# A change to a kernel

A Trainium2 kernel in raw Bass. Each change is traced through the code before it is run; then its result is given, and at the end why.

## The inputs

From the reference program:

~~~python
D_MODEL = 1024
BATCH = 1
SEQ = 256
DEPTH = 1
D_MIX = D_MODEL
ATTN_WIDTH = D_MIX // 2
CONV_WIDTH = D_MIX - ATTN_WIDTH
N_HEADS = 8
HEAD_DIM = ATTN_WIDTH // N_HEADS
CONV_KERNEL = 31
MOBA_BLOCK = 256
MOBA_TOPK = 3
Q_CHUNK = 64
ROPE_THETA = 10000.0
D_FF = -(-8 * D_MODEL // (3 * 256)) * 256
EPS = 1e-6
D_IN = 3 * ATTN_WIDTH + 2 * CONV_WIDTH
DEPTH_2 = 2
CHUNK = 64
Q_BLOCK = 128
N_MIXERS = 2
N_HEADS_2 = 16
HEAD_DIM_2 = 64
D_ATT = N_HEADS_2 * HEAD_DIM_2
SSM_GROUP = 16
D_SSM = D_MODEL
N_GROUPS = D_SSM // SSM_GROUP
STATE = 64
_FF_RAW = -(-8 * D_MODEL // 3)
D_FF_2 = -(-_FF_RAW // 256) * 256
N_FOX = (DEPTH_2 + 1) // 2
N_S5 = DEPTH_2 // 2
DT_MIN = 1e-3
DT_MAX = 1e-1
_drawn_inputs = setup_inputs
def setup_inputs(seed=0):
    out = dict(first_inputs(seed))
    for name, value in second_inputs(seed + 1).items():
        if name != "x":
            out[name + "_2"] = value
    return out
def setup_inputs(seed=0):
    import zlib
    import numpy as np
    out = dict(_drawn_inputs(seed))
    spreads = {}
    factors = {'norm1_g': 3.243,
     'glu_b': 3.31,
     'q_norm_g': 8.0,
     'k_norm_g': 8.0,
     'conv_ln_g': 3.288,
     'conv_ln_b': 3.356,
     'norm2_g': 2.704,
     'fox_q_gain_2': 4.9,
     'fox_k_gain_2': 4.862,
     's5_lam_re_2': 200.0,
     'mix_post_gain_2': 12.055,
     'ffn_pre_gain_2': 7.476,
     'ffn_post_gain_2': 42.208,
     's5_log_dt_2': 54.784,
     's5_lam_im_2': 50.032,
     's5_b_re_2': 64.0,
     's5_b_im_2': 64.0,
     's5_c_re_2': 64.0,
     's5_c_im_2': 64.0}
    for name, (base, spread) in spreads.items():
        noise = np.random.default_rng([zlib.crc32(name.encode()), seed]).standard_normal(out[name].shape)
        drawn = base * np.exp(spread * noise) if base else spread * noise
        out[name] = jnp.asarray(drawn.astype(out[name].dtype))
    for name, factor in factors.items():
        out[name] = (out[name] * factor).astype(out[name].dtype)
    return out
~~~

## The kernel

This version passes the check below. Parts that the changes do not touch are left out, as marked.

~~~python
import math
from contextlib import ExitStack
import numpy as np
import concourse.bass as bass
from concourse import mybir
F32 = mybir.dt.float32
F32R = mybir.dt.float32r
BF16 = mybir.dt.bfloat16
ACT = mybir.ActivationFunctionType
ALU = mybir.AluOpType
AX = mybir.AxisListType
P = 128
TOK = 256
RT = TOK // P
D = 1024
KT = D // P
DFF = 2816
FT = DFF // P
FP = FT // 2
EPS = 1e-6
HD = 64
H1 = 8
H2 = 16
AW = H1 * HD
TAPS = 31
TAPG = 8
WARM = 17
VCOLS = 80
NG = 64
SC = 16
T = 8
NCH = TOK // T
# ... lines 33 to 40 stand in the diff
class Program:
    def __init__(self, nc, ctx, io):
        self.nc, self.ctx, self.io = nc, ctx, io
        self.sems = {}
        self.plan_units()
        self.place()
    KINDS = {
        "nat_ready": (("n1", "ao", "f1", "fp", "fo", "f2", "s", "f3"), 2),
        "transposed": (("n1", "ao", "f1", "fp", "fo", "f2", "s", "f3"), 8),
        "high_ready": (("n1", "ao", "f1", "fp", "fo", "f2", "s", "yg", "f3"), 8),
        "act_ready": (("n1", "ao", "f1", "fp", "fo", "f2", "s", "yg", "f3"), 8),
        "squares": (("n1", "f1", "fp", "pm0", "f2", "pf0", "s", "pm1", "f3", "pf1"), 2),
        "head_sums": (("q", "k", "ln", "blk0", "blk1", "blk2", "blk3"), 1),
        "var": (NORMS, NORM_COUNTS), "rstd": (NORMS, NORM_COUNTS),
        "first": (("o1", "f1", "o2", "f2", "o3", "f3"), 1),
        "x_ready": (("f1", "fp", "pm0", "pf0", "pm1", "pf1"), 2),
        "normed": (("pm0", "pf0", "pm1", "pf1"), 2),
        "sq": (("q", "k", "blk0", "blk1", "blk2", "blk3"), 2),
# ... lines 59 to 81 left out
    def plan_units(self):
        io = self.io
        self.units = []
        self.first = {}
        def rows_by(w, cols, width):
            return w[:, cols:cols + width].rearrange("(k p) c -> p k c", p=P)
        def feature_pairs(name, w, c0, n):
            self.first[name] = len(self.units)
            for i in range(n):
                self.units.append((rows_by(w, c0 + 256 * i, 256), 8))
        def half_k(name, w, c0, blocks):
            self.first[name] = len(self.units)
            for b in range(blocks):
                for hk in range(2):
                    v = w[hk * 512:(hk + 1) * 512, c0 + 512 * b:c0 + 512 * b + 512]
                    self.units.append((v.rearrange("(k p) c -> p k c", p=P), 4))
        def k_pairs(name, w, n):
            self.first[name] = len(self.units)
            for i in range(n):
                self.units.append((w[i * 256:(i + 1) * 256, :].rearrange("(k p) c -> p k c", p=P), 2))
        def ffn(name, wg, wu, wd):
            self.first[name + ".up"] = len(self.units)
            for f in range(FP):
                self.units.append((rows_by(wg, 256 * f, 256), 8))
                self.units.append((rows_by(wu, 256 * f, 256), 8))
            k_pairs(name + ".down", wd, FT // 2)
# ... lines 108 to 114 left out
        fox = io["fox_w_in_2"][0]
        for name, c0 in (("fox", D), ("q0", 0), ("v0", 2 * D), ("k1", D + 512), ("q1", 512), ("v1", 2 * D + 512),
                         ("g0", 3 * D), ("g1", 3 * D + 512)):
            half_k(name, fox, c0, 1)
        k_pairs("o2", io["fox_w_out_2"][0], 4)
        ffn("f2", io["ffn_w_gate_2"][0], io["ffn_w_up_2"][0], io["ffn_w_down_2"][0])
        feature_pairs("s", io["s5_w_in_2"][0], 0, 4)
        feature_pairs("glu", io["s5_w_glu_2"][0], 0, 4)
        k_pairs("o3", io["s5_w_out_2"][0], 4)
        ffn("f3", io["ffn_w_gate_2"][1], io["ffn_w_up_2"][1], io["ffn_w_down_2"][1])
    def place(self):
        nc, ctx = self.nc, self.ctx
        end = nc.sbuf_usable_end
        cur = (nc.sbuf_base + 63) // 64 * 64
        def at(name, shape, dt, offset):
            return nc.alloc_sbuf_tensor_at(name, shape, dt, offset=offset)
        def fixed(name, shape, dt):
            nonlocal cur
            t = at(name, shape, dt, cur)
            self.where[name] = cur
            cur += (int(np.prod(shape[1:])) * (2 if dt == BF16 else 4) + 31) // 32 * 32
            return t
        self.where = {}
        self.x = fixed("x_res", [P, RT, D], F32)
# ... lines 139 to 147 stand in the diff
        self.tri = fixed("tri", [P, P], F32)
        self.swap = fixed("swap", [P, P], F32)
        self.identb = fixed("identb", [P, P], BF16)
        self.maskb = fixed("maskb", [P, P], BF16)
        self.vectors = fixed("vectors", [P, VCOLS + TAPS * 4], F32)
        self.vec, self.taps = self.vectors[:, 0:VCOLS], self.vectors[:, VCOLS:]
        self.mhalf = fixed("mhalf", [P, 16], F32)
        self.halfpi = fixed("halfpi", [P, 1], F32)
        self.zero1 = fixed("zero1", [P, 1], F32)
        self.ss = fixed("ss", [P, 16], F32)
        self.rdiag = fixed("rdiag", [P, RT, P], F32)
        self.rs = fixed("rs", [P, 16], F32)
        self.cosT = fixed("cosT", [P, NG], F32)
        self.sinT = fixed("sinT", [P, NG], F32)
        self.magT = fixed("magT", [P, NG], F32)
        self.qkg = fixed("qkg", [P, 4, HD], F32)
        self.nmax, self.rsum, self.rinv = (fixed(n, [P, RT, H2], F32) for n in ("nmax", "rsum", "rinv"))
        R0 = cur
        class Pen:
            def __init__(s, base, top=end):
                s.cur, s.top = base, top
            def __call__(s, name, shape, dt=F32):
                t = at(name, shape, dt, s.cur)
                self.where[name] = s.cur
# ... lines 172 to 195 left out
        pen = Pen(self.where["postgain0"], self.where["postgain0"] + 8192)
# ... lines 197 to 212 left out
        self.dtaps = at("dtaps", [P, 2 * TAPG, P], F32, self.where["nat"])
        self.sq1 = at("sq1", [P, RT, AW], F32, self.where["csig"])
        self.csq = at("csq", [P, 4, TOK], F32, self.where["csig"])
        self.rope = at("rope", [P, RT, 2, HD], F32, self.where["pt1"] + 2048)
        self.diag = at("diag", [P, 2 * P], F32, self.where["p1"])
        self.rtmp = at("rtmp", [P, AW], F32, self.where["p1"])
        self.rtmp2 = at("rtmp2", [P, AW], F32, self.where["pt1"])
        pen = Pen(R0, P0)
        self.gH, self.gL = pen("gH", [P, FT, TOK], F32R), pen("gL", [P, FT, TOK], F32R)
# ... lines 222 to 235 left out
        self.fT = at("fT", [H2, TOK], F32, self.where["p2"])
# ... lines 237 to 240 left out
        self.CT, self.ST = pen("CT", [P, NG, NCH]), pen("ST", [P, NG, NCH])
        d0 = pen.cur
        self.D0 = pen("D0", [P, NG, NCH])
        self.X33 = at("X33", [P, NG, NCH + 1], F32, d0)
        self.uT = self.nat[:].rearrange("p h (t j c) -> p h t j c", t=T, j=4)
        self.TTab = at("TTab", [P, NG, P], F32, R0)
        self.sgT, self.yoT = (at(n, [P, KT, TOK], F32, R0 + 8192 * i) for i, n in enumerate(("sgT", "yoT")))
        self.yoH, self.yoL = (at(n, [P, KT, TOK], F32R, R0 + 8192 * i) for i, n in ((2, "yoH"), (3, "yoL")))
        self.ygT = at("ygT", [P, KT, TOK], F32, self.where["Uall"])
        self.V = at("Vst", [P, NG, NCH], F32, self.where["actH"])
        self.W = at("Wst", [P, NG, NCH], F32, self.where["actL"])
        self.Ur = at("Ur", [P, 16, T, SC], F32, self.where["actL"])
        self.Vc = at("Vc", [P, 16, P], F32, self.where["actL"])
        self.Ysb = at("Ysb", [P, T, 16, SC], F32, self.where["CT"])
        self.ctmp1 = at("ctmp1", [P, NG, 16], F32, self.where["Uall"])
        self.ctmp2 = at("ctmp2", [P, NG, 16], F32, self.where["Uall"] + 4096)
        self.ps = ctx.enter_context(nc.psum_tensor("ps", [P, 8, 512], F32))
        dr = lambda n, s: nc.dram_tensor(n, s, F32, kind="Internal").ap()
# ... lines 259 to 283 stand in the diff
        s = n0 % RING
        for f in range(2):
            out = self.ps[:, bank, f * TOK:(f + 1) * TOK]
            for i, k in enumerate(order):
                if ready is not None and f == 0:
                    pe.wait_ge(*self.past(ready, i + 1))
                c = k * 256 + f * P
                wh, wl = self.whi[:, s, c:c + P], self.wlo[:, s, c:c + P]
                pe.matmul(out, wh, self.actH[:, k, :], start=(i == 0), stop=False)
                pe.matmul(out, wh, self.actL[:, k, :], start=False, stop=False)
                last = pe.matmul(out, wl, self.actH[:, k, :], start=False, stop=(i == KT - 1))
        last.then_inc(self.used, 1)
    def mm_quarter(self, pe, n0, banks, half, k, ready=None):
        if k == 0:
            pe.wait_ge(self.lo_done, n0 + 1)
        s = n0 % RING
        ka = 4 * half + k
        if ready is not None:
            pe.wait_ge(*self.past(ready, ka + 1))
        wh, wl = self.whi[:, s, k * 512:(k + 1) * 512], self.wlo[:, s, k * 512:(k + 1) * 512]
# ... lines 304 to 309 left out
        if k == 3:
            last.then_inc(self.used, 1)
    def mm_half_k(self, pe, n0, banks, half, ready=None):
        for k in range(4):
            self.mm_quarter(pe, n0, banks, half, k, ready)
    def mm_k_pair(self, pe, n0, base, xh, xl, k0, kn, waits=(), step=1, first=None):
        pe.wait_ge(self.lo_done, n0 + 1)
        s = n0 % RING
        order = [(k, r) for k in range(2) for r in range(RT)] if first is None else \
            [(k, r) for r in range(RT) for k in range(2)]
        for k, r in order:
# ... lines 321 to 324 left out
            w = [[t[:, s, k * 1024 + c * 512:k * 1024 + (c + 1) * 512] for c in range(2)]
                 for t in (self.whi, self.wlo)]
# ... lines 327 to 335 left out
        last.then_inc(self.used, 1)
# ... lines 337 to 363 left out
    def act_turn(self, act, st, banks, n=KT, gain=None):
        for kt in range(n):
            act.wait_ge(*self.past(st + "_transposed", kt + 1))
            g = 1.0 if gain is None else self.vec[:, gain + kt:gain + kt + 1]
            act.activation(self.actH[:, kt, :], self.tp_spot(kt, banks), ACT.Copy, scale=g)\
# ... lines 369 to 383 left out
    def act_norms(self, act, post, pre, base, first, used):
        for r in range(RT):
            ready = self.past(first, 1) if r == 0 else (self.used, used)
# ... lines 387 to 418 left out
    def pe_pair(self, pe, st, n0, a, f0, it=0, f_step=0, ready=None):
# ... lines 420 to 422 left out
        self.mm_features(pe, n0, a, it, ready)
        if f0 > 0:
            pe.wait_ge(*self.past(st + "_prod", f))
        self.mm_features(pe, n0 + 1, a + 1, it)
    def act_pair(self, act, st, n0, a, f0, it=0, f_step=0):
        f = f0 + f_step * it
        act.wait_ge(self.used, n0 + 4 * it + 1)
# ... lines 430 to 432 left out
        self.split_high(act, n0 + 2, it)
        self.split_high(act, n0 + 3, it)
        act.wait_ge(*self.past(st + "_prod", f + 1))
        dst = self.gH[:, bass.ds(2 * f, 2), :] if f_step else self.gH[:, 2 * f:2 * f + 2, :]
        act.activation(dst, self.prod[:].rearrange("p (a b) -> p a b", a=2), ACT.Copy)\
           .then_inc(self.sem(st + "_ghigh"), 1)
    def dve_pair(self, dve, st, n0, a, f0, it=0, f_step=0):
        f = f0 + f_step * it
        self.split_low(dve, n0 + 2, it)
        dve.wait_ge(self.used, n0 + 4 * it + 2)
# ... lines 443 to 447 left out
        self.split_low(dve, n0 + 3, it)
# ... lines 449 to 462 left out
    def pe_ffn(self, pe, st, a, prep=False):
        n = self.first[st + ".up"]
        act_ready = st + "_act_ready"
        self.over_pairs(pe, lambda dn, f0, it, fs: self.pe_pair(
            pe, st, n + dn, a, f0, it, fs, act_ready if dn == 0 else None),
            (lambda b0, it, bs: self.pe_prep(pe, a, b0, it, bs)) if prep else None)
        n = self.first[st + ".down"]
        base = self.ffn_banks(a)[2]
        for i in range(FT // 2):
            if i == 0:
                pe.wait_ge(*self.past(act_ready, KT))
            pe.wait_ge(*self.past(st + "_glow", i + 1))
            self.mm_k_pair(pe, n + i, base, self.gH, self.gL, 2 * i, FT,
                           first=st + "_first" if i == FT // 2 - 1 else None)
            if prep and i % 2 == 1:
                self.pe_prep(pe, a, FP + i // 2)
    def act_ffn(self, act, st, a, prep=False):
        n = self.first[st + ".up"]
        self.over_pairs(act, lambda dn, f0, it, fs: self.act_pair(act, st, n + dn, a, f0, it, fs),
# ... lines 482 to 488 stand in the diff
    def dve_ffn(self, dve, st, a):
# ... lines 490 to 496 stand in the diff
        b = b0 + step * it
        half = b0 // 2 + it if step else b0 // 2
        done = self.sem("prep_pool")
        s = b0 % 2
        if b0 > 0:
            pool.wait_ge(*self.past("prep_kmul", b if b0 == 1 else b - 1))
            pool.wait_ge(*self.past(f"prep_stored{s}", 48 * half + 1))
        g = bass.ds(GB * b, GB) if step else slice(GB * b, GB * b + GB)
        def times(out, f, w, n):
            return pool.tensor_tensor(out, f[:, g, :].unsqueeze(3).to_broadcast([P, GB, n, SC]),
                                      w[:, g, :].unsqueeze(2).to_broadcast([P, GB, n, SC]), ALU.mult)
        if b0 > 0:
            pool.wait_ge(done, 6 * b)
        r, o, t = self.rtb[:, s], self.ob[:, s], self.otmp
        times(r, self.G1, self.BB1, T).then_inc(done, 1)
        times(t[:, :, 0:T, :], self.G2, self.BB2, T).then_inc(done, 1)
        pool.wait_ge(done, 6 * b + 2)
        pool.tensor_tensor(r, r, t[:, :, 0:T, :], ALU.add).then_inc(done, 1)
# ... lines 515 to 519 left out
    def pe_prep(self, pe, a, b0, it=0, step=0):
# ... lines 521 to 535 left out
    def act_prep(self, act, a, b0, it=0, step=0):
# ... lines 537 to 541 left out
        act.activation(self.rsb[:, s], self.ps[:, a + 2, :].rearrange("p (i c) -> p i c", i=GB), ACT.Copy)\
           .then_inc(self.sem("prep_rout"), 1)
        act.wait_ge(*self.past("prep_kmul", b + 1))
        act.activation(self.ksb[:, s, P:2 * P], self.ps[:, a + 3, 0:P], ACT.Copy)\
# ... lines 546 to 635 left out
    def act_heads(self, act, st, dst, heads, banks, first_fill):
        w = dst.shape[0]
        for f in range((heads[1] - heads[0]) // 2):
# ... lines 639 to 641 left out
            act.activation(dst[:, h:h + 2, :], self.ps[0:w, banks[n % 2], :].rearrange("p (h t) -> p h t", h=2),
                           ACT.Copy).then_inc(self.sem(st + "_heads_out"), 1)
# ... lines 644 to 797 left out
def build(nc, io, out):
    with ExitStack() as ctx:
        m = Program(nc, ctx, io)
        sem, ps, first = m.sem, m.ps, m.first
# ... lines 802 to 805 left out
        def _(sp):
            for r in range(RT):
                sp.dma_start(m.x[:, r, :], X_IN[r * P:(r + 1) * P, :]).then_inc(sem(f"x_in{r}"), 16)
            def ffn(st, wg, wu):
                n = first[st + ".up"]
                def pair(n0, c, it):
                    for i, w in enumerate((wg, wu)):
                        v = w[:, bass.ds(c, 256)] if it is not None else w[:, c:c + 256]
                        m.load_unit(sp, n0 + i, v.rearrange("(k p) c -> p k c", p=P), 0 if it is None else it)
                pair(n, 0, None)
                with sp.Fori(0, (FP - 1) // 2) as it:
                    for j in range(2):
                        pair(n + 2 + 2 * j, 256 * (1 + j) + 512 * it, it)
                return n + 2 * FP
            n = 0
            starts = {first["f1.up"]: ("f1", io["w_gate"][0], io["w_up"][0]),
                      first["f2.up"]: ("f2", io["ffn_w_gate_2"][0], io["ffn_w_up_2"][0]),
                      first["f3.up"]: ("f3", io["ffn_w_gate_2"][1], io["ffn_w_up_2"][1])}
            while n < len(m.units):
                if n in starts:
                    n = ffn(*starts[n])
                else:
                    if n == first["o3"] + 1:
                        sp.wait_ge(*m.past("v_done", 4))
                        for t in range(T):
                            sp.dma_start(m.TTab[SC * t:SC * t + SC].rearrange("c (b i) w -> c b i w", i=GB),
                                         m.Kd.rearrange("(i h c) b w -> h c b i w", i=GB, h=2)[
                                             1, :, :, :, P - SC * t:2 * P - SC * t]).then_inc(sem("t_in"), 16)
                    m.load_unit(sp, n, m.units[n][0])
                    n += 1
            for r in range(RT):
                sp.wait_ge(*m.past("pf1_x_ready", r + 1))
                sp.dma_start(out[0, r * P:(r + 1) * P, :], m.x[:, r, :]).then_inc(sem("stored"), 16)
            sp.wait_ge(*m.past("stored", 16 * RT))
        @block.gpsimd
        def _(pool):
            c = pool_constants(m, pool)
            m.pool_rstd(pool, "n1", D, "n1_squares")
            pool.wait_ge(*m.past("qk_in", 16 * 2))
            for i in (0, 2):
                c(pool.tensor_scalar(m.qkg[:, i, :], m.qkg[:, i, :], HD ** -0.5, None, ALU.mult))
            for i in range(2):
                for r in range(RT):
                    g = m.qkg[:, i, :]
# ... lines 850 to 922 left out
        def _(pe):
# ... lines 924 to 980 left out
            n = first["fox"]
# ... lines 982 to 1114 left out
            for i in range(4):
                m.mm_k_pair(pe, first["o3"] + i, 4, m.yoH, m.yoL, 2 * i, KT, (("yo_low", i + 1),), step=0,
# ... lines 1117 to 1121 left out
        def _(act):
# ... lines 1123 to 1127 left out
            m.split_high(act, 0)
            act.wait_ge(*m.past("vectors_in", 16))
            m.act_turn(act, "n1", (4, 5, 6, 7, 2, 3), gain=N1)
            m.split_high(act, 1)
# ... lines 1132 to 1138 left out
            m.split_high(act, 2)
            m.split_high(act, 3)
            m.split_high(act, 4)
            for j in range(4):
                act.wait_ge(m.used, first["u"] + 3 + j // 2)
                act.activation(m.csig[:, j, :], ps[:, 2 + j // 2, (j % 2) * TOK:(j % 2 + 1) * TOK], ACT.Sigmoid,
                               bias=m.vec[:, GLUB + 4 + j:GLUB + 5 + j]).then_inc(sem("sig"), 1)
            m.split_high(act, 5)
            m.split_high(act, 6)
            m.split_high(act, 7)
            def head_squares(st, banks, unit, sq):
                act.wait_ge(m.used, unit)
# ... lines 1151 to 1162 left out
            m.split_high(act, 8)
            def tap_diagonals(g):
                ks = range(TAPG * g, min(TAPG * g + TAPG, TAPS))
                for k in ks:
                    i = act.activation(m.dtaps[:, k % (2 * TAPG), :], m.ident[:], ACT.Copy,
# ... lines 1168 to 1171 left out
            m.split_high(act, 9)
            act.wait_ge(*m.past("q_head_sums", 1))
            head_squares("k", (6, 7), first["k"] + 2, m.sq1)
            m.split_high(act, 10)
            m.split_high(act, 11)
            m.act_heads(act, "a1", m.qt, (0, H1), (2, 3), 0)
            for r in range(RT):
                act.wait_ge(m.used, first["v"] + 2)
                act.activation(m.vn[:, r, :], ps[:, r, :], ACT.Copy).then_inc(sem("v_out"), 1)
# ... lines 1181 to 1187 left out
                if h == 5:
                    act.wait_ge(*m.past("ln_centred", 1))
                    act.activation(m.csq[:], m.cacc[:], ACT.Square).then_inc(sem("ln_sq"), 1)
            m.act_turn(act, "ao", (0, 1, 2), n=4)
            act.wait_ge(*m.past("powers", 1))
            for out, src, sign in s5_power_tables(m)[:4]:
                act.activation(out, src, ACT.Copy, scale=sign).then_inc(sem("tables_a"), 1)
            m.split_high(act, 12)
            act.wait_ge(*m.past("ln_second", 1))
            act.wait_ge(*m.past("ln_normed", 1))
            def cv_high(j):
                act.wait_ge(*m.past("cv_silu", j + 1))
                act.activation(m.actH[:, 4 + j, :], m.csq[:, j, :], ACT.Copy).then_inc(sem("cv_high"), 1)
            for j in range(4):
                act.activation(m.csq[:, j, :], m.cacc[:, j, :], ACT.Silu, scale=m.vec[:, LNG + j:LNG + j + 1],
                               bias=m.vec[:, LNB + j:LNB + j + 1]).then_inc(sem("cv_silu"), 1)
                if j > 0:
                    cv_high(j - 1)
# ... lines 1206 to 1215 stand in the diff
            for i in range(2):
                act.wait_ge(*m.past(f"prep_stored{i}", 48 * (NBLK // 2) + 1))
            act.dma_start(m.wf[:], io["fox_w_in_2"][0][:, 4 * D:4 * D + H2].rearrange("(k p) c -> p k c", p=P))\
               .then_inc(sem("wf_in"), 16)
            act.dma_start(m.fb[:], io["fox_b_f_2"].to_broadcast([P, H2])).then_inc(sem("fb_in"), 16)
            act.dma_start(m.gb[0][:], io["mix_post_gain_2"][0:1, :].to_broadcast([P, D])).then_inc(sem("gain0_in"), 16)
            act.dma_start(m.gb[1][:], io["ffn_post_gain_2"][0:1, :].to_broadcast([P, D])).then_inc(sem("gain1_in"), 16)
# ... lines 1223 to 1229 stand in the diff
            act.wait_ge(*m.past("f_exp", 1))
            act.activation(m.fl[:, 3], m.fl[:, 2], ACT.Ln, bias=1.0).then_inc(sem("f_ln"), 1)
            n = first["fox"]
            def block_out(i, banks):
                act.wait_ge(m.used, n + 2 * i + 2)
                half = i // 3 if i < 6 else i - 6
                for r in range(RT):
                    b = ps[:, banks[r], :]
                    if i < 6 and i % 3 < 2:
                        t = (m.ka, m.qa)[i % 3]
                        act.activation(t[:, r, 8 * half:8 * half + 8, 0:HD], b.rearrange("p (h d) -> p h d", d=HD),
                                       ACT.Copy).then_inc(sem("fox_out"), 1)
                    else:
                        f, dst = (ACT.Copy, m.va) if i < 6 else (ACT.Sigmoid, m.ga)
                        act.activation(dst[:, r, 512 * half:512 * half + 512], b, f).then_inc(sem("fox_out"), 1)
            def block_squares(i):
                if i < 6 and i % 3 < 2:
                    half, t = i // 3, (m.ka, m.qa)[i % 3]
# ... lines 1248 to 1254 left out
                           .then_inc(sem(f"blk{blk}_sq"), 1)
            for i in range(3):
                if i > 0:
                    m.split_high(act, n + 2 * i + 2)
                block_out(i, (4, 5) if i == 1 else (6, 7))
                m.split_high(act, n + 2 * i + 3)
                block_squares(i)
            m.act_heads(act, "a2", m.kt2, (0, 8), (2, 3), 0)
            m.act_heads(act, "a2", m.qt2, (0, 8), (2, 3), 4)
            for h in range(16):
                m.act_attention(act, "a2", h, m.p2, rsum, nmax, (0, 1))
                for j in units_done(h):
                    if j % 2 == 1:
                        block_out(j // 2, (6, 7) if h < 8 else (4, 5))
                        block_squares(j // 2)
                    m.split_high(act, n + j + 2)
                if h == 7:
                    m.act_heads(act, "a2", m.kt2, (8, 16), (2, 3), 8)
# ... lines 1273 to 1284 stand in the diff
            act.dma_start(m.RTab[:], m.Rd).then_inc(sem("r_in"), 16)
            act.dma_start(m.OTab[:], m.Od).then_inc(sem("o_in"), 16)
            act.wait_ge(*m.past("pf0_normed", 2))
            act.dma_start(m.gb[1][:], io["ffn_post_gain_2"][1:2, :].to_broadcast([P, D])).then_inc(sem("gain1_in"), 16)
            m.act_turn(act, "s", (4, 5, 6, 7, 2, 3), gain=MIXPRE + 8)
            def yo_high(i):
# ... lines 1291 to 1297 stand in the diff
                    act.activation(m.uT[:, :, :, i, :], ps[:, i, :].rearrange("p (h c t) -> p h t c", h=2, t=T),
                                   ACT.Copy).then_inc(sem("ut_a"), 1)
                if i < 3:
                    m.split_high(act, n + 2 + i)
            for h in range(2):
                act.wait_ge(*m.past("u_chunked", 2 * h + 1))
                act.activation(m.Ur[:, 8 * h:8 * h + 8, 0:4, :].rearrange("p q t c -> p t q c"),
                               ps[:, 4 + 2 * h, :].rearrange("p (t q c) -> p t q c", t=4, q=8), ACT.Copy)\
                   .then_inc(sem("ur_a"), 1)
            for b in range(2):
                act.wait_ge(*m.past("u_turned", b + 1))
                act.activation(m.Uall[:, 4 * b:4 * b + 4, :, :],
                               ps[:, b, :].rearrange("p (q j c) -> p q j c", q=4, j=4), ACT.Copy)\
                   .then_inc(sem("u_out_a"), 1)
            for b in (0, 2):
                act.wait_ge(*m.past("v_done", b + 1))
                act.activation(m.Vc[:, 4 * b:4 * b + 4, :], ps[:, 4 + b, :].rearrange("p (q s) -> p q s", q=4),
                               ACT.Copy).then_inc(sem("vc_a"), 1)
            for b in (0, 2):
                act.wait_ge(*m.past("v_turned", b + 1))
                act.activation(m.V[:].rearrange("p (j q) c -> p q j c", j=4)[:, 4 * b:4 * b + 4],
                               ps[:, b, :].rearrange("p (q j c) -> p q j c", q=4, j=4), ACT.Copy)\
                   .then_inc(sem("vo_a"), 1)
            m.split_high(act, n + 5)
            for b in (0, 2):
                act.wait_ge(*m.past("y_done", b + 1))
                act.activation(m.Ysb[:, :, 4 * b:4 * b + 4, :].rearrange("p t q c -> p q t c"),
                               ps[:, b, :].rearrange("p (q t c) -> p q t c", q=4, t=T), ACT.Copy)\
                   .then_inc(sem("y_out_a"), 1)
            for i, kt in enumerate(Y_ORDER + (None,)):
                if kt is not None:
                    act.wait_ge(*m.past("y_sum", i + 1))
                    act.activation(m.ygT[:, kt, :], m.ygT[:, kt, :], ACT.Gelu_apprx_tanh).then_inc(sem("gelu"), 1)
                if i > 0:
                    act.wait_ge(*m.past("gelu", i))
                    act.activation(m.actH[:, Y_ORDER[i - 1], :], m.ygT[:, Y_ORDER[i - 1], :], ACT.Copy)\
                       .then_inc(sem("yg_high_ready"), 1)
            n = first["glu"]
            for i in range(4):
                act.wait_ge(m.used, n + i + 1)
                act.activation(m.sgT[:, 2 * i:2 * i + 2, :], ps[:, i, :].rearrange("p (k t) -> p k t", k=2), ACT.Sigmoid)\
                   .then_inc(sem("glu_sig"), 1)
                m.split_high(act, n + 2 + i)
                if i > 0:
# ... lines 1342 to 1352 stand in the diff
        def _(dve):
            c = Chain(dve, sem("dve_chain"))
            s5 = {k: v[:] for k, v in m.small.items()}
            m.dve_scale(dve, "n1")
            m.split_low(dve, 0)
            dve.wait_ge(*m.past("vectors_in", 16))
            m.dve_turn(dve, "n1", (4, 5, 6, 7, 2, 3), gain=N1)
            for i in range(1, 5):
                m.split_low(dve, i)
            for j in range(4):
                dve.wait_ge(*m.past("sig", j + 1))
                dve.scalar_tensor_tensor(m.hpad[:, j, TAPS - 1:], ps[:, j // 2, (j % 2) * TOK:(j % 2 + 1) * TOK],
                                         m.vec[:, GLUB + j:GLUB + j + 1], m.csig[:, j, :], ALU.add, ALU.mult)\
                   .then_inc(sem("glu"), 1)
            m.split_low(dve, 5)
            dve.wait_ge(*m.past("angle", 1))
            dve.scalar_tensor_tensor(s5["ab"], s5["thr"], -1.0, s5["thr"], ALU.mult, ALU.max)\
               .then_inc(sem("abs_angle"), 1)
# ... lines 1371 to 1391 left out
            def head_norms(st, banks, t, ki, unit):
# ... lines 1393 to 1395 left out
                if st == "q":
                    conv(4)
                    m.split_low(dve, unit)
# ... lines 1399 to 1404 left out
                for r in range(RT):
# ... lines 1406 to 1416 left out
                    if st == "q" and r == 0:
                        m.split_low(dve, unit + 1)
                    dve.wait_ge(*m.past(st + "_ready", r + 1))
            conv(6)
            m.split_low(dve, 6)
            conv(4)
            m.split_low(dve, 7)
            head_norms("q", (4, 5), m.qn, 0, 8)
            head_norms("k", (6, 7), m.kn, 1, 10)
            m.split_low(dve, 10)
            m.split_low(dve, 11)
# ... lines 1428 to 1447 left out
                                  ps[:, r, :].rearrange("p (h d) -> p h d", d=HD),
                                  rinv[:, r, 0:H1].unsqueeze(2).to_broadcast([P, H1, HD]), ALU.mult)\
                   .then_inc(sem("ao_nat_ready"), 1)
            m.dve_turn(dve, "ao", (0, 1, 2), n=4)
            dve.wait_ge(*m.past("ln_rstd", 1))
            for r in range(RT):
                dve.tensor_scalar(m.diag[:, r * P:(r + 1) * P], m.ident[:], m.rs[:, r:r + 1], None, ALU.mult)\
                   .then_inc(sem("ln_diag"), 1)
            dve.wait_ge(*m.past("powers", 1))
            for out, src, sign in s5_power_tables(m)[4:]:
                dve.tensor_scalar(out, src, sign, None, ALU.mult).then_inc(sem("tables_d"), 1)
            dve.wait_ge(*m.past("ln_spread", 1))
            dve.tensor_tensor(m.cacc[:], m.cacc[:], ps[:, 3:4, 0:TOK].to_broadcast([P, 4, TOK]), ALU.mult)\
               .then_inc(sem("ln_normed"), 1)
            m.split_low(dve, 12)
            for j in range(4):
                dve.wait_ge(*m.past("cv_high", j + 1))
                dve.tensor_tensor(m.actL[:, 4 + j, :], m.csq[:, j, :], m.actH[:, 4 + j, :].bitcast(F32),
# ... lines 1466 to 1471 stand in the diff
                    xr = m.x[:, r, :].rearrange("p (a b) -> p a b", a=2)
                    dve.tensor_tensor(xr, xr, m.acc_row(base, r), ALU.add).then_inc(sem(st + "_x_ready"), 1)
# ... lines 1474 to 1480 stand in the diff
            m.dve_scale(dve, "fp")
# ... lines 1482 to 1488 stand in the diff
            dve.wait_ge(*m.past("f_turned", 1))
            dve.wait_ge(*m.past("fb_in", 16))
            c(dve.tensor_tensor(m.fl[:, 0], ps[:, 0, 0:2 * H2].rearrange("p (r h) -> p r h", r=2),
                                m.fb[:].unsqueeze(1).to_broadcast([P, RT, H2]), ALU.add))
            dve.scalar_tensor_tensor(m.fl[:, 1], m.fl[:, 0], -1.0, m.fl[:, 0], ALU.mult, ALU.max)\
               .then_inc(sem("f_abs"), 1)
            dve.wait_ge(*m.past("f_ln", 1))
            dve.scalar_tensor_tensor(m.fl[:, 1], m.fl[:, 0], 0.0, m.fl[:, 3], ALU.min, ALU.subtract)\
               .then_inc(sem("logf"), 1)
            def head_sums(blk):
                st = f"blk{blk}"
                dve.wait_ge(*m.past(st + "_sq", 2))
                dve.reduce_sum(m.ss[:], m.sq2[:].rearrange("p r (h d) -> p (r h) d", d=HD), AX.X)\
                   .then_inc(sem(st + "_head_sums"), 1)
            def head_norm(blk):
                dve.wait_ge(*m.past(f"blk{blk}_rstd", 1))
                t, h0 = (m.ka, m.qa)[blk % 2], 8 * (blk // 2)
                for r in range(RT):
# ... lines 1507 to 1509 left out
            for i in range(3):
                if i > 0:
                    m.split_low(dve, n + 2 * i + 2)
                    head_norm(i - 1)
                m.split_low(dve, n + 2 * i + 3)
# ... lines 1515 to 1522 left out
            def others(h):
# ... lines 1524 to 1538 left out
                for j in units_done(7 if h == 8 and not second else h):
                    m.split_low(dve, n + j + 2)
# ... lines 1541 to 1543 left out
                c(dve.reciprocal(rinv[:, :, h0:h0 + 8], rsum[:, :, h0:h0 + 8]))
                for r in range(RT):
                    dve.tensor_tensor(m.nat[:, r, 64 * h0:64 * h0 + 512].rearrange("p (h d) -> p h d", d=HD),
                                      ps[:, banks[r], :].rearrange("p (h d) -> p h d", d=HD),
                                      rinv[:, r, h0:h0 + 8].unsqueeze(2).to_broadcast([P, 8, HD]), ALU.mult)\
                       .then_inc(sem(done), 1)
            second = False
            m.dve_attention(dve, "a2", (0, 8), m.pt2, nmax, (0, 1), (2, 3), others)
            half_out(0, (4, 5), "half_out")
            second = True
            m.dve_attention(dve, "a2", (8, 16), m.pt2, nmax, (0, 1), (2, 3), others)
            half_out(1, (6, 7), "half_out")
            dve.wait_ge(*m.past("fox_out", 16))
            for r in range(RT):
                dve.wait_ge(*m.past("half_out", 3 + r))
                dve.wait_ge(*m.past("fo_gated", r + 1))
                t = m.nat[:, r, 512:D]
                dve.tensor_tensor(t, t, m.ga[:, r, 512:D], ALU.mult).then_inc(sem("fo_nat_ready"), 1)
            m.dve_turn(dve, "fo", (0, 1, 2, 3))
# ... lines 1563 to 1580 stand in the diff
                    dve.tensor_copy(m.uT[:, :, :, i, :], ps[:, i, :].rearrange("p (h c t) -> p h t c", h=2, t=T))\
                       .then_inc(sem("ut_d"), 1)
                if i < 3:
                    m.split_low(dve, n + 2 + i)
            for h in range(2):
                dve.wait_ge(*m.past("u_chunked", 2 * h + 2))
                dve.tensor_copy(m.Ur[:, 8 * h:8 * h + 8, 4:8, :].rearrange("p q t c -> p t q c"),
                                ps[:, 5 + 2 * h, :].rearrange("p (t q c) -> p t q c", t=4, q=8))\
                   .then_inc(sem("ur_d"), 1)
            for b in range(2, 4):
                dve.wait_ge(*m.past("u_turned", b + 1))
                dve.tensor_copy(m.Uall[:, 4 * b:4 * b + 4, :, :],
                                ps[:, b, :].rearrange("p (q j c) -> p q j c", q=4, j=4)).then_inc(sem("u_out_d"), 1)
            flat = lambda a: a.rearrange("p g c -> p (g c)")
            grp = [slice(16 * j, 16 * j + 16) for j in range(4)]
            for b in (1, 3):
                dve.wait_ge(*m.past("v_done", b + 1))
                dve.tensor_copy(m.Vc[:, 4 * b:4 * b + 4, :], ps[:, 4 + b, :].rearrange("p (q s) -> p q s", q=4))\
# ... lines 1599 to 1620 left out
            m.split_low(dve, n + 5)
# ... lines 1622 to 1635 left out
                                         m.vec[:, SKIP + kt:SKIP + kt + 1], yT[:, :, j, :], ALU.mult, ALU.add)\
                   .then_inc(sem("y_sum"), 1)
                if i > 2:
                    yg_low(i - 3)
            for i in range(5, 8):
                yg_low(i)
            def yo_low(i):
                dve.wait_ge(*m.past("yo_high", i + 1))
                t = slice(2 * i, 2 * i + 2)
                dve.tensor_tensor(m.yoL[:, t, :], m.yoT[:, t, :], m.yoH[:, t, :].bitcast(F32), ALU.subtract)\
                   .then_inc(sem("yo_low"), 1)
            n = first["glu"]
            for i in range(4):
                dve.wait_ge(*m.past("glu_sig", i + 1))
                t = slice(2 * i, 2 * i + 2)
                dve.tensor_tensor(m.yoT[:, t, :], m.ygT[:, t, :], m.sgT[:, t, :], ALU.mult).then_inc(sem("gated"), 1)
                m.split_low(dve, n + 2 + i)
                if i > 0:
# ... lines 1654 to 1665 stand in the diff
       "s5_w_glu_2", "s5_w_out_2", "mix_post_gain_2", "ffn_post_gain_2", "ffn_w_gate_2", "ffn_w_up_2",
       "ffn_w_down_2"]
def rope_table():
    pos = np.arange(TOK, dtype=np.float32)
    inv = np.float32(10000.0) ** (-np.arange(0, HD, 2, dtype=np.float32) / np.float32(HD))
    ang = pos[:, None] * inv[None, :]
    cos, sin = np.cos(ang), np.sin(ang)
    table = np.stack([np.concatenate([cos, cos], 1), np.concatenate([-sin, sin], 1)], 1).astype(np.float32)
    return table.reshape(RT, P, 2, HD).transpose(1, 0, 2, 3)
def lay_out(inputs):
    a = {name: np.asarray(inputs[name]) for name in inputs}
    pieces = lambda v: v.reshape(-1, P).T
    twice = lambda v: np.concatenate([v, v], 0)
    vec = [pieces(a[n]) for n in ("norm1_g", "norm2_g", "mix_pre_gain_2", "ffn_pre_gain_2", "glu_b", "dw_b",
                                  "conv_ln_g", "conv_ln_b", "s5_d_2")]
    vec.append(np.zeros((P, VCOLS - SKIP - KT), np.float32))
    taps = a["dw_w"][0].reshape(TAPS, 4, P).transpose(2, 0, 1).reshape(P, TAPS * 4)
    arrays = {name: a[name] for name in BIG}
# ... lines 1684 to 1692 left out
def kernel(**inputs):
# ... lines 1694 to 1697 left out
    io = {name: nc.dram_tensor(f"in_{name}", a.shape, mybir.dt.from_np(a.dtype), kind="ExternalInput").ap()
# ... lines 1699 to 1703 left out
~~~

## The check

Each version is built for the chip and then run in the instruction-level simulator with its race detector on. The run must end, and the outputs must be finite and agree with the reference within bounds. A version can fail by a data race, a semaphore race, a deadlock, NaN or inf, wrong values, a read of memory that it has not written, or a refusal by the build. The simulator fills memory that was never written with NaN and refuses most reads of bytes that still belong to an earlier tile. The race detector takes semaphore waits and drains, with what follows from them, as order. Queue order serves between TensorE's matmuls and transposes, except in the row-tile case below; on another engine it does not order a compute instruction's write after an earlier compute instruction's read, whatever the distance. It also counts as data races, when nothing orders them, two engines on one PSUM bank and 32-partition quadrant, reads included; two matmuls from different row tiles of one tiling mode into one bank and quadrant; and two Pool instructions in which different Q7 cores both read or both write the same 16 partitions, the cores being counted from each operand's start partition. A wait on an engine's compute instruction covers its earlier compute instructions. Most reads of SBUF or PSUM bytes last written under another tensor's name are refused, padding included.

## Change 1, to the kernel above

~~~diff
--- before.py
+++ after.py
@@ -33,8 +33,7 @@
 GB = 4
 NBLK = NG // GB
 UNIT = 2048
-RAW = 4
-RING = 2
+RING = 4
 NEG = -3.0e38
 NORMS = ("n1", "q", "k", "ln", "f1", "fp", "blk0", "blk1", "blk2", "blk3", "pm0", "f2", "pf0", "s", "pm1", "f3", "pf1")
 NORM_COUNTS = {st: 1 if st in ("q", "k", "ln") or st[:3] == "blk" else RT for st in NORMS}
@@ -139,9 +138,9 @@
         self.nat = fixed("nat", [P, RT, D], F32)
         self.actH = fixed("actH", [P, KT, TOK], F32R)
         self.actL = fixed("actL", [P, KT, TOK], F32R)
-        self.wraw = fixed("wraw", [P, RAW, UNIT], F32)
+        self.wraw = fixed("wraw", [P, RING, UNIT], F32)
+        self.wlo = at("wlo", [P, RING, UNIT], F32R, self.where["wraw"])
         self.whi = fixed("whi", [P, RING, UNIT], F32R)
-        self.wlo = fixed("wlo", [P, RING, UNIT], F32R)
         self.gb = [fixed(f"postgain{i}", [P, D], F32) for i in range(2)]
         self.ident = fixed("ident", [P, P], F32)
         self.ones = fixed("ones", [P, P], F32)
@@ -259,25 +258,23 @@
         self.Rd, self.Od = dr("R_dram", [P, NG, P]), dr("O_dram", [P, NG, P])
         self.Kd = dr("K_dram", [P, NBLK, 2 * P])
         s = self.sem
-        self.landed = [s(f"raw_landed{i}") for i in range(RAW)]
+        self.landed = [s(f"raw_landed{i}") for i in range(RING)]
         self.hi_done, self.lo_done, self.used = s("hi_done"), s("lo_done"), s("unit_used")
     def load_unit(self, sp, n0, view, it=0):
         n = n0 + 4 * it
-        if n0 >= RAW:
-            sp.wait_ge(self.lo_done, n - RAW + 1)
+        if n0 >= RING:
+            sp.wait_ge(self.used, n - RING + 1)
         k = view.shape[1]
-        dst = self.wraw[:, n0 % RAW, :].rearrange("p (k c) -> p k c", k=k)
-        sp.dma_start(dst, view).then_inc(self.landed[n0 % RAW], 16)
+        dst = self.wraw[:, n0 % RING, :].rearrange("p (k c) -> p k c", k=k)
+        sp.dma_start(dst, view).then_inc(self.landed[n0 % RING], 16)
     def split_high(self, act, n0, it=0):
         n = n0 + 4 * it
-        act.wait_ge(self.landed[n0 % RAW], 16 * (n0 // RAW + 1) + 16 * it)
-        if n0 >= RING:
-            act.wait_ge(self.used, n - RING + 1)
-        act.activation(self.whi[:, n0 % RING, :], self.wraw[:, n0 % RAW, :], ACT.Copy).then_inc(self.hi_done, 1)
+        act.wait_ge(self.landed[n0 % RING], 16 * (n0 // RING + 1) + 16 * it)
+        act.activation(self.whi[:, n0 % RING, :], self.wraw[:, n0 % RING, :], ACT.Copy).then_inc(self.hi_done, 1)
     def split_low(self, dve, n0, it=0):
         n = n0 + 4 * it
         dve.wait_ge(self.hi_done, n + 1)
-        dve.tensor_tensor(self.wlo[:, n0 % RING, :], self.wraw[:, n0 % RAW, :],
+        dve.tensor_tensor(self.wlo[:, n0 % RING, :], self.wraw[:, n0 % RING, :],
                           self.whi[:, n0 % RING, :].bitcast(F32), ALU.subtract).then_inc(self.lo_done, 1)
     def mm_features(self, pe, n0, bank, it=0, ready=None, order=range(KT)):
         pe.wait_ge(self.lo_done, n0 + 4 * it + 1)
@@ -482,7 +479,7 @@
                         (lambda b0, it, bs: self.act_prep(act, a, b0, it, bs)) if prep else None)
         n = self.first[st + ".down"]
         for i in range(FT // 2):
-            if n + i + 2 < len(self.units) and i < FT // 2 - 1:
+            if n + i + 2 < len(self.units):
                 self.split_high(act, n + i + 2)
             if prep and i % 2 == 1:
                 self.act_prep(act, a, FP + i // 2)
@@ -490,7 +487,7 @@
         n = self.first[st + ".up"]
         self.over_pairs(dve, lambda dn, f0, it, fs: self.dve_pair(dve, st, n + dn, a, f0, it, fs))
         n = self.first[st + ".down"]
-        for i in range(FT // 2 - 1):
+        for i in range(FT // 2):
             if n + i + 2 < len(self.units):
                 self.split_low(dve, n + i + 2)
     def pool_prep(self, pool, b0, it=0, step=0):
@@ -1206,10 +1203,10 @@
             cv_high(3)
             m.split_high(act, 13)
             m.split_high(act, 14)
+            m.split_high(act, 15)
             for r in range(RT):
                 m.act_squares(act, "f1", m.x[:, r, :], r, *m.past("f1_x_ready", r + 1))
             m.act_turn(act, "f1", (0, 1, 2, 3, 6, 7), gain=N2)
-            m.split_high(act, 15)
             m.act_ffn(act, "f1", 4, prep=True)
             for r in range(RT):
                 m.act_squares(act, "fp", m.x[:, r, :], r, *m.past("fp_x_ready", r + 1))
@@ -1223,7 +1220,6 @@
             m.act_turn(act, "fp", (0, 1, 2, 3, 4, 5), gain=MIXPRE)
             act.wait_ge(*m.past("wf_in", 16))
             act.activation(m.wfH[:], m.wf[:], ACT.Copy).then_inc(sem("wf_high"), 1)
-            m.split_high(act, first["fox"] + 1)
             m.split_high(act, first["fox"] + 2)
             act.wait_ge(*m.past("f_abs", 1))
             act.activation(m.fl[:, 2], m.fl[:, 1], ACT.Exp, scale=-1.0).then_inc(sem("f_exp"), 1)
@@ -1273,12 +1269,11 @@
                     m.act_heads(act, "a2", m.qt2, (8, 16), (2, 3), 12)
             m.act_turn(act, "fo", (0, 1, 2, 3))
             n = first["o2"]
-            for i in range(3):
+            for i in range(4):
                 m.split_high(act, n + 2 + i)
             m.act_norms(act, "pm0", "f2", 4, "o2_first", n + 4)
             act.dma_start(m.gb[0][:], io["mix_post_gain_2"][1:2, :].to_broadcast([P, D])).then_inc(sem("gain0_in"), 16)
             m.act_turn(act, "f2", (0, 1, 2, 3, 6, 7), gain=FFNPRE)
-            m.split_high(act, n + 5)
             m.act_ffn(act, "f2", 4)
             n = first["s"]
             m.act_norms(act, "pf0", "s", 0, "f2_first", n)
@@ -1291,7 +1286,6 @@
                 act.wait_ge(*m.past("gated", i + 1))
                 act.activation(m.yoH[:, 2 * i:2 * i + 2, :], m.yoT[:, 2 * i:2 * i + 2, :], ACT.Copy)\
                    .then_inc(sem("yo_high"), 1)
-            m.split_high(act, n + 1)
             for i in range(4):
                 if i % 2 == 0:
                     act.wait_ge(m.used, n + i + 1)
@@ -1342,11 +1336,10 @@
                     yo_high(i - 1)
             yo_high(3)
             n = first["o3"]
-            for i in range(1, 4):
+            for i in range(1, 5):
                 m.split_high(act, n + 1 + i)
             m.act_norms(act, "pm1", "f3", 4, "o3_first", n + 4)
             m.act_turn(act, "f3", (0, 1, 2, 3, 6, 7), gain=FFNPRE + 8)
-            m.split_high(act, n + 5)
             m.act_ffn(act, "f3", 4)
             m.act_norms(act, "pf1", None, 0, "f3_first", len(m.units))
         @block.vector
@@ -1466,6 +1459,7 @@
                                   ALU.subtract).then_inc(sem("conv_low"), 1)
             m.split_low(dve, 13)
             m.split_low(dve, 14)
+            m.split_low(dve, 15)
             def residual(st, base, first, used):
                 for r in range(RT):
                     dve.wait_ge(*(m.past(first, 1) if r == 0 else (m.used, used)))
@@ -1474,7 +1468,6 @@
             residual("f1", 4, "o1_first", m.first["o1"] + 4)
             m.dve_scale(dve, "f1")
             m.dve_turn(dve, "f1", (0, 1, 2, 3, 6, 7), gain=N2)
-            m.split_low(dve, 15)
             m.dve_ffn(dve, "f1", 4)
             n = first["fox"]
             residual("fp", 0, "f1_first", n)
@@ -1482,7 +1475,6 @@
             m.dve_turn(dve, "fp", (0, 1, 2, 3, 4, 5), gain=MIXPRE)
             dve.wait_ge(*m.past("wf_high", 1))
             dve.tensor_tensor(m.wfL[:], m.wf[:], m.wfH[:].bitcast(F32), ALU.subtract).then_inc(sem("wf_split"), 1)
-            m.split_low(dve, n + 1)
             dve.wait_ge(*m.past("f_done", 1))
             dve.tensor_copy(m.fT[:], ps[0:H2, 3, 0:TOK]).then_inc(sem("f_out"), 1)
             m.split_low(dve, n + 2)
@@ -1563,18 +1555,16 @@
             for j in units_done(15):
                 m.split_low(dve, n + j + 2)
             n = first["o2"]
-            for i in range(3):
+            for i in range(4):
                 m.split_low(dve, n + 2 + i)
             m.dve_postnorm(dve, "pm0", 4, m.gb[0], "gain0_in", 16)
             m.dve_scale(dve, "f2")
             m.dve_turn(dve, "f2", (0, 1, 2, 3, 6, 7), gain=FFNPRE)
-            m.split_low(dve, n + 5)
             m.dve_ffn(dve, "f2", 4)
             m.dve_postnorm(dve, "pf0", 0, m.gb[1], "gain1_in", 16)
             n = first["s"]
             m.dve_scale(dve, "s")
             m.dve_turn(dve, "s", (4, 5, 6, 7, 2, 3), gain=MIXPRE + 8)
-            m.split_low(dve, n + 1)
             for i in range(4):
                 if i % 2 == 1:
                     dve.wait_ge(m.used, n + i + 1)
@@ -1654,12 +1644,11 @@
                     yo_low(i - 1)
             yo_low(3)
             n = first["o3"]
-            for i in range(1, 4):
+            for i in range(1, 5):
                 m.split_low(dve, n + 1 + i)
             m.dve_postnorm(dve, "pm1", 4, m.gb[0], "gain0_in", 32)
             m.dve_scale(dve, "f3")
             m.dve_turn(dve, "f3", (0, 1, 2, 3, 6, 7), gain=FFNPRE + 8)
-            m.split_low(dve, n + 5)
             m.dve_ffn(dve, "f3", 4)
             m.dve_postnorm(dve, "pf1", 0, m.gb[1], "gain1_in", 32)
 BIG = ["x", "w_in", "w_out", "w_gate", "w_up", "w_down", "fox_w_in_2", "fox_b_f_2", "fox_w_out_2", "s5_w_in_2",
~~~

### Trace

1. The hunks, in order.
 - Constants: `RAW` goes, `RING = 4`.
 - `place`: `wraw` keeps 4 slots, `wlo` becomes an alias of `wraw`'s bytes, and `whi` grows from 2 slots to 4.
 - `load_unit`: its wait changes from `lo_done` to `used`. `split_high`: loses its `used` wait. `split_low`: now writes the slot that it reads.
 - `act_ffn` and `dve_ffn` down loops: one more split each, at i = 10.
 - ACT and DVE streams: the split of 15 moves earlier; `fox`+1, `s`+1, `o2`+5 and `o3`+5 move into preceding loops.
 - The SP block is untouched.

2. Space. Before: wraw 4·8192 + whi 2·8192 + wlo 2·8192 = 65536 bytes per partition. After: wraw 32768 + whi 32768 = 65536. `postgain0` and everything after it keep their offsets, so the aliases built on them do not move.

3. Names and the in-place write. Does any reader meet bytes written under another name? The DMA writes `wraw`; ACT and DVE read `wraw`; DVE then writes `wlo` over it; PE reads `wlo`; the next DMA writes `wraw` again. Every unit fills all 2048 elements (8·256, 4·512, 2·1024), so no stale part remains. The DVE subtract is fp32 with two SBUF tensor inputs, and output equals input 0 exactly. The Trainium skill gives `tensor_tensor` no 2-port mode, so the split-halves overlap hazard does not arise. All operands start at partition 0.

4. Slot reuse. Does a DMA overwrite bytes still being read? `sp.wait_ge(self.used, n - RING + 1)` waits for the matmul that consumed unit n−4. That matmul waited on `lo_done`, DVE waited on `hi_done`, and ACT had read the slot by then. `split_high` of unit n writes `whi` after `landed`, whose DMA was issued after that same wait, so the removed `used` wait is covered transitively. Each slot has its own semaphore and one DMA in flight.

5. Unit numbers from the printed plan. `u` has 4 units and q, k, v have 2 each, agreeing with `head_norms("q", ..., 8)` as look-ahead. `o1` is 10 to 13, `f1.up` 14 to 35, `f1.down` 36 to 46, `fox` 47 to 62, `o2` 63 to 66, `f2.up` 67 to 88, down 89 to 99, `s` 100 to 103, `glu` 104 to 107, `o3` 108 to 111, `f3.up` 112 to 133, down 134 to 144. The part before `fox` is unprinted, but the relation `glu` = `o3` − 4 is printed: `feature_pairs("glu", ..., 4)` comes directly before `k_pairs("o3", ..., 4)`.

6. Is each unit split once and in order? f1 down, i = 0, 5, 10 gives 38, 43, 48; 48 is `fox`+1, whose old line is gone. f2 down at i = 10 gives 101 = `s`+1, also removed below. f3 stops at 144 through `n + i + 2 < len(self.units)`. `o2` gives 65 to 68, and `range(1, 5)` on `o3` gives 110 to 113. DVE mirrors each. Counts agree.

7. Do the moved splits block? Split 15 needs unit 15 landed, hence `used` ≥ 12, which is two `o1` units; their operands are produced earlier on ACT and DVE. Split 48 needs `used` ≥ 45, by which point ACT has issued its preps through i = 9. Split 68 needs `used` ≥ 65, and 113 needs 110. Each asks only for PE work whose printed inputs come earlier in the streams.

8. Do the removed waits leave an overwrite open? `act_turn` for f1 overwrites `actH` only after `f1_x_ready`, which DVE raises after `used` ≥ `o1`+4. For fp, `residual("fp", 0, "f1_first", n)` waits `used` ≥ 47. For f2 and f3, `act_norms(..., n + 4)` waits on the whole output projection. Those lines order the writes.

9. The SP queue is the remaining consumer of the changed wait, and it carries more than weights. At `if n == first["o3"] + 1:` it waits `v_done` 4 and then issues the eight `m.TTab` DMAs that raise `t_in`. These follow `load_unit` of unit `o3` = 108 in SP program order.

10. When does SP get past the load of 108? Before: `lo_done` ≥ 108 − 4 + 1 = 105, meaning unit 104 has been split. `split_low(dve, n + 2 + i)` in the `s` loop reaches 104 at i = 2, ahead of the chunk, V and Y work, so SP moved on to `TTab` early. After: 105 needs `used` ≥ 102, 106 needs 103, 107 needs 104 (all of `s` consumed), and 108 needs `used` ≥ 105. The 105th increment is the matmul of unit 104, the first `glu` unit.

11. Can PE run unit 104 without `TTab`? The glu product takes `actH` and `actL` in the yg form. ACT writes `actH` from `ygT` after `gelu`, `gelu` waits on `y_sum`, `y_sum` follows `Ysb`, and `Ysb` is copied after `y_done`. The PE lines that form Y are left out. The printed lifetime still settles where `TTab` is needed: it sits at `R0`, and `sgT` at the same `R0` is written right after the first glu unit (`act.wait_ge(m.used, n + i + 1)` with i = 0). So `TTab` can only serve the Y stage, between `v_done` and glu.

12. The cycle: SP waits at unit 108 for `used` ≥ 105; PE's unit 104 waits for yg; yg waits for Y; Y waits for `t_in`; the `t_in` DMAs stand behind SP's wait. Nothing else issues them in the printed code. ACT stops at `y_done` and DVE behind it.

13. Could another route free SP? `used` is raised only by PE at the end of a unit, and units are consumed in order; after `s`, its value is 104. One more is required, and it is the one that is blocked.

14. Weighing: the aliasing, slot reuse, split order and moved splits all close. The `TTab` load, placed for a prefetch depth measured in `lo_done`, is now gated by a glu matmul that depends on it. This holds on every schedule. The forecast is a hang in the S5 layer.

Verdict before the run: it deadlocks (chance of passing: 4 in 100).

### Result

The version deadlocked.

~~~text
DeadlockException: Deadlock detected!
simulate(): machine quiescent with 41 timeline(s) still parked — deadlock:
  core 0 I-1151: parked on SemWait { wait: SyncWait { sync_type: semaphore, id: 115, ant_name: Some("all_squares"), wait_mode: sem_ge_imm, wait_value: Some(15), wait_reg: None }, receive_overhead_ns: 35 }
  core 0 I-386: parked on SemWait { wait: SyncWait { sync_type: semaphore, id: 106, ant_name: Some("unit_used"), wait_mode: sem_ge_imm, wait_value: Some(105), wait_reg: None }, receive_overhead_ns: 0 }
  core 0 I-4628: parked on SemWait { wait: SyncWait { sync_type: semaphore, id: 110, ant_name: Some("t_in"), wait_mode: sem_ge_imm, wait_value: Some(128), wait_reg: None }, receive_overhead_ns: 12 }
  core 0 I-6556: parked on SemWait { wait: SyncWait { sync_type: semaphore, id: 201, ant_name: Some("y_done"), wait_mode: sem_ge_imm, wait_value: Some(1), wait_reg: None }, receive_overhead_ns: 8 }
[cut]
~~~

## Trying a fix

Step 12 found this fault. `unit_used` 105 is SP's wait in `load_unit` for unit 108; `t_in` 128 is the full count of the eight `m.TTab` DMAs behind it; `y_done` 1 is ACT's wait for Y. The listing is cut after these.

~~~diff
--- before.py
+++ after.py
@@ -823,5 +823,5 @@
                     n = ffn(*starts[n])
                 else:
-                    if n == first["o3"] + 1:
+                    if n == first["o3"]:
                         sp.wait_ge(*m.past("v_done", 4))
                         for t in range(T):
~~~

SP now issues the `m.TTab` DMAs after load 107 and before its wait for `used` 105. Load 107 needs only 104, all of `s`, and `v_done` needs no later load: ACT and DVE split only through 104 before V. Splits 108 to 113 then need counts up to 110, all reachable. The `v_done` wait still guards the bytes at `R0`, and `t_in` still reaches 128. The remaining risk is a race in the later tail, which the deadlock hid. Chance of passing: 91 in 100.

The patched version passed the check.

The run confirms the cure: the cycle is gone, and no race in the later tail shows (not run on a chip). The aliasing stays whole. No order is added that matters: load 108 waits for the first `glu` matmul anyway, which comes after `v_done`. That `v_done` needs no later load rests partly on left-out PE lines; the pass agrees. The other printed DMAs that stand behind a load's wait on SP are later weight loads, which serve later units, and the output stores, which no matmul reads.

## Why change 1 failed

The rule comes from the code: SP issues in program order, so a DMA behind a wait must not feed the work that the wait counts. Before the change the load of the first `o3` unit needed only the split of the first `glu` unit, done in the `s` loop. A chip would hang too (not run); the Trainium skill's page on debugging hangs lists an unsatisfiable set of semaphore waits as a cause.

The trace in hindsight. The forecast was right. Step 12 decided it, on step 10's count. Step 11 inferred from `sgT` sharing `R0` that the Y stage needs `TTab`, since the PE lines are left out; the deadlock message and the pass after `TTab` moved ahead of the load bear it out. Step 5 took the first ten units partly from left-out lines; the message agrees with `o3` = 108. The patched version keeps the aliasing, slot reuse and moved splits of steps 3 to 8, so the checker accepts them; that settles nothing about the chip.

To carry over. When a prefetch wait moves from "split" to "consumed", recompute for each load which matmul must finish first, and check every other DMA queued behind that load for data which that matmul needs, directly or through the work before it.
